# A change to a kernel

A Trainium2 kernel in Tile. Each change is traced through the code before it is run; then its result is given, and at the end why.

## The inputs

From the reference program:

~~~python
D_MODEL = 1024
BATCH = 1
SEQ = 2048
DEPTH = 1
N_HEADS = 16
N_KV_HEADS = 4
HEAD_DIM = 64
ATTN_WIDTH = N_HEADS * HEAD_DIM
KV_WIDTH = N_KV_HEADS * HEAD_DIM
WINDOW = 128
BLOCK = 128
REL_BUCKETS = 32
REL_MAX_DIST = 128
NEG_INF = -1e30
HYENA_WIDTH = 1024
HYENA_ORDER = 2
SHORT_CONV = 3
FILTER_EMB = 33
FILTER_HIDDEN = 64
DECAY_FAST = 0.3
DECAY_SLOW = 1.5
DECAY_TARGET = 1e-2
N_BRANCHES = 2
SPLIT_SIZES = (ATTN_WIDTH, KV_WIDTH, KV_WIDTH, ATTN_WIDTH,
               (HYENA_ORDER + 1) * HYENA_WIDTH, HYENA_WIDTH, N_BRANCHES * D_MODEL)
IN_COLS = ATTN_WIDTH + 2 * KV_WIDTH + ATTN_WIDTH + (HYENA_ORDER + 1) * HYENA_WIDTH + HYENA_WIDTH + N_BRANCHES * D_MODEL
DEEPNORM_ALPHA = (2 * DEPTH) ** 0.25
DEEPNORM_BETA = (8 * DEPTH) ** -0.25
LN_EPS = 1e-5
kernel_name = "hybrid_swa_hyena_deepnorm_encoder"
_drawn_inputs = setup_inputs
def setup_inputs(seed: int = 0) -> dict:
    key = jax.random.key(seed)
    ks = jax.random.split(key, 24)
    f32 = jnp.float32
    nrm = lambda k, shape, sc: jax.random.normal(k, shape, f32) * sc
    L_ = DEPTH
    C3 = (HYENA_ORDER + 1) * HYENA_WIDTH
    return {
        "x": nrm(ks[0], (BATCH, SEQ, D_MODEL), 1.0),
        "w_in": nrm(ks[1], (L_, D_MODEL, IN_COLS), D_MODEL ** -0.5),
        "rel_bias": nrm(ks[2], (REL_BUCKETS, N_HEADS), 0.5),
        "attn_sink": nrm(ks[3], (L_, N_HEADS), 0.5),
        "conv_w": nrm(ks[4], (L_, SHORT_CONV, C3), SHORT_CONV ** -0.5),
        "conv_b": nrm(ks[5], (L_, C3), 0.01),
        "filt_w1": nrm(ks[6], (L_, FILTER_EMB, FILTER_HIDDEN), FILTER_EMB ** -0.5),
        "filt_b1": nrm(ks[7], (L_, FILTER_HIDDEN), 0.1),
        "filt_w2": nrm(ks[8], (L_, FILTER_HIDDEN, FILTER_HIDDEN), FILTER_HIDDEN ** -0.5),
        "filt_b2": nrm(ks[9], (L_, FILTER_HIDDEN), 0.1),
        "filt_w3": nrm(ks[10], (L_, FILTER_HIDDEN, FILTER_HIDDEN), FILTER_HIDDEN ** -0.5),
        "filt_b3": nrm(ks[11], (L_, FILTER_HIDDEN), 0.1),
        "filt_w4": nrm(ks[12], (L_, FILTER_HIDDEN, 2 * HYENA_WIDTH), 0.05 * FILTER_HIDDEN ** -0.5),
        "filt_freq": 1.0 + nrm(ks[13], (L_, FILTER_HIDDEN), 0.05),
        "hyena_skip": nrm(ks[14], (L_, HYENA_WIDTH), 1.0),
        "w_branch_attn": nrm(ks[15], (L_, ATTN_WIDTH, D_MODEL), DEEPNORM_BETA * ATTN_WIDTH ** -0.5),
        "w_branch_hyena": nrm(ks[16], (L_, HYENA_WIDTH, D_MODEL), DEEPNORM_BETA * HYENA_WIDTH ** -0.5),
        "w_out": nrm(ks[17], (L_, D_MODEL, D_MODEL), DEEPNORM_BETA * D_MODEL ** -0.5),
        "ln_g": 1.0 + nrm(ks[18], (L_, D_MODEL), 0.01),
        "ln_b": nrm(ks[19], (L_, D_MODEL), 0.01),
    }
def setup_inputs(seed=0):
    import zlib
    import numpy as np
    out = dict(_drawn_inputs(seed))
    spreads = {}
    factors = {'rel_bias': 8.0,
     'attn_sink': 8.0,
     'conv_b': 31.504,
     'filt_b1': 8.0,
     'filt_b2': 7.515,
     'filt_b3': 7.564,
     'filt_freq': 8.0,
     'w_branch_attn': 4.906,
     'ln_g': 33.704,
     'ln_b': 32.981}
    for name, (base, spread) in spreads.items():
        noise = np.random.default_rng([zlib.crc32(name.encode()), seed]).standard_normal(out[name].shape)
        drawn = base * np.exp(spread * noise) if base else spread * noise
        out[name] = __import__('jax').numpy.asarray(drawn.astype(out[name].dtype))
    for name, factor in factors.items():
        out[name] = (out[name] * factor).astype(out[name].dtype)
    return out
~~~

## The kernel

This version passes the check below. Parts that the changes do not touch are left out, as marked.

~~~python
import math
from contextlib import ExitStack
import concourse.bass as bass
import concourse.tile as tile
from concourse import mybir
from concourse._compat import with_exitstack
F32 = mybir.dt.float32
F32R = mybir.dt.float32r
AF = mybir.ActivationFunctionType
ALU = mybir.AluOpType
AX = mybir.AxisListType
P = 128
S = 2048
D = 1024
NH = 16
NKV = 4
HD = 64
KT = 8
NCH = 4
CH = 512
NBLK = 16
T_Q, T_K, T_V, T_AG, T_HY, T_HG, T_BR = 0, 8, 10, 12, 20, 44, 52
FILL_N, FILL_A, FILL_GAP, FILL_B, AY = 4, 0.55, 0.09, 0.3, 6
W_RING = 5
PRE = 2
BR_AT = (range(6, 16, 2), range(0, 16, 2))
PARTS = ((0.5, 0.5, 1.0), (0.5, 0.5, 1.0))
BIGN = ("A11", "A12", "S2", "S1")
XOPS = ("A11", "A12", "S2", "S1", "S3", "A22", "S4")
XOP = dict(M1="A11", M2="A12", M3="S4", M4="A22", M5="S1", M6="S2", M7="S3")
WOP = dict(M1="B11", M2="B21", M3="B22", M4="T4", M5="T1", M6="T2", M7="T3")
TDEF = dict(T1=("B12", "B11"), T2=("B22", "T1"), T3=("B22", "B12"), T4=("B21", "T2"))
ACC = dict(M1=("Y", True), M2=("X", True), M3=("Z", False), M4=("Y", False), M5=("Z", True),
           M6=("Y", False), M7=("Y", False))
ALPHA = 2.0 ** 0.25
LN_EPS = 1e-5
MAGIC = 12582912.0
# ... lines 38 to 41 left out
def hybrid_layer_kernel(ctx: ExitStack, tc: tile.TileContext, a: dict, out: bass.AP):
    nc = tc.nc
    mm = nc.tensor.matmul
    def mmo(*args, **kw):
        tc.keep_in_program_order(nc.tensor.matmul(*args, **kw))
    def split(hi, lo, src, eng=None):
        nc.scalar.copy(out=hi, in_=src)
        return (eng or nc.vector).tensor_tensor(out=lo, in0=src, in1=hi.bitcast(F32), op=ALU.subtract)
    def raw_dma(o, i):
        nc.sync.dma_start(out=o.bitcast(F32), in_=i.bitcast(F32))
    dram = ctx.enter_context(tc.tile_pool(name="dram", bufs=1, space=bass.MemoryType.DRAM))
    const = ctx.enter_context(tc.tile_pool(name="const", bufs=1))
    ps = ctx.enter_context(tc.tile_pool(name="ps", bufs=1, space=bass.MemoryType.PSUM, reuse_waits="tile"))
# ... lines 55 to 57 left out
    def bank(k):
        if k in rota:
            turn[k] += 1
            k = rota[k][turn[k] % len(rota[k])]
        return ps.tile([P, CH], F32, name="ps_" + k, bufs=banks[k])
    zth_d = dram.tile([S, D], F32R, name="zth_d")
    ztl_d = dram.tile([S, D], F32R, name="ztl_d")
    xg_d = dram.tile([KT, P, S], F32R, name="xg_d")
    ag_d = dram.tile([KT, P, S], F32, name="ag_d")
    br_d = dram.tile([16, P, S], F32, name="br_d")
    ya_d = dram.tile([KT, P, S], F32R, name="ya_d")
    at_d = dram.tile([KT, P, S], F32, name="at_d")
    kk_d = dram.tile([NKV, P, S], F32R, name="kk_d")
    vv_d = dram.tile([NKV, P, NBLK, P], F32R, name="vv_d")
    zk_d = dram.tile([P, 32, 2, 2, CH], F32R, name="zk_d")
    gc_d = [dram.tile([P, 32, CH], F32R, name=f"gc_d{g}") for g in range(2)]
    s2_d = dram.tile([P, 32, 4, P], F32R, name="s2_d")
    ib_d = dram.tile([P, 2, 2, P], F32R, name="ib_d")
    yc_d = dram.tile([S, D], F32, name="yc_d")
    vec_d = dram.tile([NH, 512], F32, name="vec_d")
    rep_d = dram.tile([NH, P, 512], F32, name="rep_d")
    q_d = dram.tile([KT, P, S], F32R, name="q_d")
    xi_d = {n: dram.tile([P, 4, CH], F32R, name="xi_" + n) for n in XOPS}
    wi_d = {n: dram.tile([P, KT, D], F32R, name="i_" + n) for n in ("w_branch_attn", "w_out", "w_branch_hyena")}
    h_d = dram.tile([P, 64, 32], F32, name="h_d")
    ident = const.tile([P, P], F32, name="ident")
    sink = const.tile([P, NH], F32, name="sink")
    def transpose(o, i):
        return nc.tensor.transpose(out=o, in_=i, identity=ident)
    def transpose_o(o, i):
        tc.keep_in_program_order(transpose(o, i))
    def pool(name):
        return tc.tile_pool(name=name, bufs=1, reuse_waits="tile")
# ... lines 91 to 93 left out
    big = ctx.enter_context(tc.tile_pool(name="big", bufs=1, side="right", reuse_waits="tile"))
    def big_tiles(n):
        return tuple(big.tile([P, 4, CH], F32R, name=f"x{n}{p}") for p in "hl")
    def load_big(key, engs):
        wh, wl = [], []
        for i, n in enumerate(BIGN):
            h, l = big_tiles(n)
            raw_dma(l, wi_d[key][:, 2 * i:2 * i + 2].rearrange("p a (b c) -> p (a b) c", b=2))
            for k in range(4):
                split(h[:, k], l[:, k], l[:, k].bitcast(F32), engs[k % 2])
            for t, w in ((h, wh), (l, wl)):
                v = t.rearrange("p (a b) c -> p a (b c)", a=2)
                w += [v[:, 0], v[:, 1]]
        return wh, wl
    with p1:
        xpool = fx.enter_context(tc.tile_pool(name="xpool", bufs=1, side="right", reuse_waits="tile"))
        wpool = px.enter_context(tc.tile_pool(name="wpool", bufs=1, side="right", reuse_waits="tile"))
        edge = const.tile([P, 24, 2], F32, name="edge")
        gedge = const.tile([P, KT], F32, name="gedge")
        zedge = const.tile([P, KT], F32, name="zedge")
        cw = const.tile([P, 24, 4], F32, name="cw")
        def consts():
            nc.sync.dma_start(out=cw, in_=a["conv"])
            nc.sync.dma_start(out=ident, in_=a["ident"])
            nc.sync.dma_start(out=sink, in_=a["attn_sink"].partition_broadcast(P))
        xops, xparts = {}, {}
        def x_half():
            return xpool.tile([P, 2, CH], F32R, name="xq", bufs=12)
        def alloc_x():
            for n in XOPS:
                parts = [big_tiles(n)] if n in BIGN else [(x_half(), x_half()) for _ in range(2)]
                xparts[n] = parts
                xops[n] = [[t[i][:, k] for t in parts for k in range(4 // len(parts))] for i in range(2)]
        def w_raw():
            return wpool.tile([P, KT, P], F32, name="w_raw", bufs=3)
        def w_tmp():
            return wpool.tile([P, 4, P], F32, name="w_tmp", bufs=3)
        def load_x(p, c, k, dst):
            nc.sync.dma_start(out=dst, in_=a["xT"][:, 2 * p + c, k::4])
        def sums_x(k, r0, r1, tmp, engs):
            def op(i0, i1, f=ALU.subtract):
                o = tmp()
                nc.vector.tensor_tensor(out=o, in0=i0, in1=i1, op=f)
                return o
# ... lines 138 to 146 left out
        def split_x(n, k, e, src):
            h, l = xops[n]
            split(h[k], l[k], src, e)
        def sums_next(k):
            def tmp():
                return hyp[0].tile([P, CH], F32, name="xs", bufs=7)
            def op(o, i0, i1, f=ALU.subtract):
                nc.vector.tensor_tensor(out=o, in0=i0, in1=i1, op=f)
                return o
            def put(n, t):
                nc.sync.dma_start(out=xi_d[n][:, k].bitcast(F32), in_=t)
# ... lines 158 to 170 left out
        class Unit:
            def __init__(self, t0, t1, dst, done):
                self.t, self.dst, self.done = (t0, t1), dst, done
                self.raw, self.ops, self.tmp = None, {}, {}
            def load(self):
                if self.raw is None:
                    self.raw = [w_raw() for _ in range(2)]
                    for r, t in zip(self.raw, self.t):
                        nc.sync.dma_start(out=r, in_=a["w_in"][t])
            def src(self, n):
                if n[0] == "B":
                    return self.raw[int(n[2]) - 1][:, 4 * int(n[1]) - 4:4 * int(n[1])]
                if n not in self.tmp:
                    i0, i1 = (self.src(x) for x in TDEF[n])
                    self.tmp[n] = w_tmp()
                    w_sum[0].tensor_tensor(out=self.tmp[n], in0=i0, in1=i1, op=ALU.subtract)
                return self.tmp[n]
            def prep(self, m):
                self.load()
                v = self.src(WOP[m])
                h = wpool.tile([P, 4, P], F32R, name="w_h", bufs=W_RING)
                l = wpool.tile([P, 4, P], F32R, name="w_l", bufs=W_RING)
                last_split[:] = [split(h, l, v, nc.gpsimd)]
                self.ops[m] = h, l
# ... lines 195 to 237 left out
        def finish(u, m, o):
            def keep(n):
                u.tmp[n] = wpool.tile([P, CH], F32, name=n)
                nc.scalar.copy(out=u.tmp[n], in_=o)
            def add(ti, c, src, n):
                d = u.dst(ti, c)
                nc.vector.tensor_tensor(out=d, in0=src, in1=u.tmp.pop(n), op=ALU.add)
                u.done(ti, c, d)
# ... lines 246 to 260 left out
        def run(gen):
            for _ in gen:
                pass
        def write_z(tp, q, j):
            zh = hyp[0].tile([P, 4, P], F32R, name="zh", bufs=2)
            zl = hyp[0].tile([P, 4, P], F32R, name="zl", bufs=2)
            split(zh, zl, tp.rearrange("p (i c) -> p i c", i=4))
            for t_, d_ in ((zh, zth_d), (zl, ztl_d)):
                raw_dma(d_[q * CH:(q + 1) * CH, j * P:(j + 1) * P].rearrange("(i p) c -> p i c", p=P), t_)
# ... lines 270 to 272 left out
        def load_s1z(pl):
            s1z = pl.tile([P, 2, P], F32R, name="s1z")
            nc.gpsimd.dma_start(out=s1z, in_=a["c_s1z"])
            return s1z
        def z_pairs(fl, s1z, g, p0):
            gs = slice(g * CH, (g + 1) * CH)
            zt = fl.tile([P, 2, CH], F32R, name="zt", bufs=2)
# ... lines 280 to 283 left out
            for i in range(2):
# ... lines 285 to 287 left out
                zo = fl.tile([P, CH], F32, name="zo", bufs=2)
# ... lines 289 to 292 left out
        def hy_stage(p):
            base = 1024 * p
            with pool(f"hy{p}") as hy:
                hyp[0] = hy
                def raw(i):
                    t = hy.tile([P, 1026], F32, name="u", bufs=2) if i < 2 else \
                        hy.tile([P, 1025], F32, name="cv", bufs=3)
                    return t[:, 0:1024].rearrange("p (a c) -> p a c", a=2)
                def new_u(t):
                    u = hy.tile([P, 1026], F32, name="u", bufs=2)
                    if p == 0:
                        nc.gpsimd.memset(u[:, 0:2], 0.0)
                    else:
                        nc.gpsimd.tensor_copy(out=u[:, 0:2], in_=edge[:, t])
                    return u
                def conv(t, u):
                    y = hy.tile([P, 1025], F32, name="cv", bufs=3)
# ... lines 310 to 320 left out
                def z_unit(j):
                    ts, us, ys, cnt = (8 + j, 16 + j), {}, {}, [0, 0]
                    def dst(ti, c):
                        if ti not in us:
                            us[ti] = new_u(ts[ti])
                        return us[ti][:, 2 + c * CH:2 + c * CH + CH]
                    def done(ti, c, d):
# ... lines 328 to 343 left out
                        if p == 1 and j % 4 == 3:
                            tp = bank("b")
                            transpose(tp[0:4, 0:P], zedge[:, j - 3:j + 1])
                            zh = hy.tile([P, 4, P], F32R, name="zh", bufs=2)[0:4, 0]
                            zl = hy.tile([P, 4, P], F32R, name="zl", bufs=2)[0:4, 0]
# ... lines 349 to 364 left out
                def g_unit(j):
                    us, gs, x0, cnt = {}, {}, {}, [0, 0]
                    def dst(ti, c):
                        if ti == 0:
                            if 0 not in us:
                                us[0] = new_u(j)
                            return us[0][:, 2 + c * CH:2 + c * CH + CH]
                        gs[c] = hy.tile([P, CH], F32, name="gate", bufs=2)
                        return gs[c]
# ... lines 374 to 397 left out
                if p == 0:
# ... lines 399 to 413 left out
                    for k in range(4):
                        sums_x(k, r0[k], r1[k],
                               lambda: hy.tile([P, CH], F32, name="xs", bufs=7),
# ... lines 417 to 427 left out
        def ev_dst(pl):
            def dst(ti, c):
                return pl.tile([P, CH], F32, name="ev", bufs=2)
            return dst
        def store_unit(pl, t, d_, i, p, func=None):
            def done(ti, c, d):
                if func is not None:
                    nc.scalar.activation(out=d, in_=d, func=func)
                cc = 2 * p + c
                nc.sync.dma_start(out=d_[i + ti, :, cc * CH:(cc + 1) * CH].bitcast(F32), in_=d)
            return Unit(t, t + 1, ev_dst(pl), done)
        def k_unit(pl, p):
            def done(t, c, d):
                cc = 2 * p + c
                for h in range(2):
                    hr = slice(h * 64, h * 64 + 64)
                    ks = pl.tile([P, CH], F32R, name="ks", bufs=2)
                    nc.scalar.mul(out=ks[0:64], in_=d[hr], mul=0.125)
                    nc.vector.scalar_tensor_tensor(out=ks[64:128], in0=d[hr], scalar=0.125,
                                                   in1=ks[0:64].bitcast(F32), op0=ALU.mult, op1=ALU.subtract)
                    raw_dma(kk_d[2 * t + h, :, cc * CH:(cc + 1) * CH], ks)
            return Unit(T_K, T_K + 1, ev_dst(pl), done)
        def v_unit(pl, p):
            def done(t, c, d):
                cc = 2 * p + c
                tp = bank("c")
                for i in range(4):
                    transpose(tp[:, i * P:(i + 1) * P], d[:, i * P:(i + 1) * P])
                vs = pl.tile([P, 2, 4, 2, HD], F32R, name="vs")
                tpv = tp.rearrange("p (i h d) -> p h i d", i=4, h=2)
                for h in range(2):
                    split(vs[:, h, :, 0], vs[:, h, :, 1], tpv[:, h])
                    raw_dma(vv_d[2 * t + h, :, 4 * cc:4 * cc + 4], vs[:, h].rearrange("p i a d -> p i (a d)"))
            return Unit(T_V, T_V + 1, ev_dst(pl), done)
        def ag_units(pl, p, ts=range(0, KT, 2)):
            return [store_unit(pl, T_AG + t, ag_d, t, p, AF.Silu) for t in ts]
        def q_units(pl, p, ts=range(0, KT, 2)):
            return [store_unit(pl, T_Q + t, q_d, t, p) for t in ts]
        def br_units(pl, p, ts=range(0, 16, 2)):
            return [store_unit(pl, T_BR + t, br_d, t, p) for t in ts]
        def filter_mlp(fl):
            Hv = h_d.rearrange("p a b -> p (a b)")
            fv = fl.tile([P, 4], F32, name="fv")
            nc.sync.dma_start(out=fv, in_=a["filt_vec"])
            w1 = fl.tile([66, P], F32, name="w1")
            w2 = fl.tile([P, P], F32, name="w2")
            w3 = fl.tile([P, P], F32, name="w3")
# ... lines 475 to 477 left out
            for c in range(NCH):
                ft = fl.tile([66, CH], F32, name="ft", bufs=2)
                nc.sync.dma_start(out=ft, in_=a["feat"][:, c * CH:(c + 1) * CH])
                cur = ft
                for l, w in enumerate((w1, w2, w3)):
                    o = bank("a")
                    mm(o, w, cur, start=True, stop=True)
                    y = fl.tile([P, CH], F32, name="sy", bufs=2)
                    k = fl.tile([P, CH], F32, name="sk", bufs=2)
# ... lines 487 to 496 left out
                    if l < 2:
                        cur = fl.tile([P, CH], F32, name="sh", bufs=2)
                    else:
                        cur = fl.tile([P, CH], F32, name="H", bufs=2)
                    nc.scalar.activation(out=cur, in_=y, func=AF.Sin)
                nc.sync.dma_start(out=Hv[:, c * CH:(c + 1) * CH], in_=cur)
            rb = fl.tile([32, NH], F32, name="rb")
            nc.sync.dma_start(out=rb, in_=a["rel_bias"])
            oh = fl.tile([32, 512], F32, name="ft", bufs=2)
            nc.sync.dma_start(out=oh, in_=a["onehot"])
            mk = fl.tile([NH, 512], F32, name="sy", bufs=2)
# ... lines 508 to 510 left out
            vec = fl.tile([NH, 512], F32, name="sk", bufs=2)
# ... lines 512 to 515 left out
        def filter_setup(fl, wr):
            dl = fl.tile([P, D], F32, name="dl")
            nc.sync.dma_start(out=dl, in_=a["absdelta"].partition_broadcast(P))
            tn = fl.tile([P, 32], F32, name="tn")
            nc.sync.dma_start(out=tn, in_=a["tneg"])
            w4h = fl.tile([P, D], F32R, name="w4h")
            w4l = fl.tile([P, D], F32R, name="w4l")
            for g in range(2):
                gs = slice(g * CH, (g + 1) * CH)
                w4r = wr.tile([P, CH], F32, name="sy", bufs=2)
                nc.sync.dma_start(out=w4r, in_=a["filt_w4"][:, gs])
                split(w4h[:, gs], w4l[:, gs], w4r)
            s1k = fl.tile([P, 2, P], F32R, name="s1k")
            nc.gpsimd.dma_start(out=s1k, in_=a["c_s1k"])
            return dl, tn, w4h, w4l, s1k
        def filter_quads(fl, cs):
            dl, tn, w4h, w4l, s1k = cs
            def filt_quad(q):
                hs = fl.tile([P, 8, 64], F32, name="hs", bufs=2)
# ... lines 535 to 539 left out
                hh = fl.tile([P, 8, 64], F32R, name="hh")
                hl = fl.tile([P, 8, 64], F32R, name="hl")
                split(hh, hl, hs, nc.gpsimd)
                for i in range(4):
# ... lines 544 to 546 left out
                    for g in range(2):
# ... lines 548 to 552 left out
                        dc = fl.tile([P, CH], F32, name="dc", bufs=3)
                        nc.scalar.activation(out=dc, in_=dl[:, gs], func=AF.Exp, scale=tn[:, pr:pr + 1])
                        nc.vector.tensor_tensor(out=dc, in0=o, in1=dc, op=ALU.mult)
                        if pr == 0:
                            sk = fl.tile([P, CH], F32, name="ko", bufs=3)
                            nc.sync.dma_start(out=sk[0:1], in_=a["hyena_skip"][:, gs])
                            nc.vector.tensor_tensor(out=dc[0:1], in0=dc[0:1], in1=sk[0:1], op=ALU.add)
                        th = fl.tile([P, CH], F32R, name="th", bufs=3)
                        tl = fl.tile([P, CH], F32R, name="tl", bufs=3)
# ... lines 562 to 566 left out
                        ko = fl.tile([P, CH], F32, name="ko", bufs=3)
# ... lines 568 to 571 left out
        def attention(p, at, last=None):
            groups = (((0, 2), (3, 4), (5, 6)), ((7, 9), (10, 12), (13, 15)))[p]
            kvt = {}
            def load_kv(kv):
                kt, vt = [], {}
                for g, (b0, b1) in enumerate(groups):
                    k0, k1 = max(b0 - 1, 0), min(b1 + 1, NBLK - 1)
                    k_ = at.tile([P, (k1 - k0 + 1) * P], F32R, name=f"k{g}")
# ... lines 580 to 583 left out
                    v_ = at.tile([P, v1 - v0 + 1, P], F32R, name=f"v{g}")
# ... lines 585 to 593 left out
            def take(n):
                n = int(n) - taken[0]
                for _ in range(max(n, 0)):
                    next(fill, None)
                    taken[0] += 1
# ... lines 599 to 601 left out
            def setup(i):
# ... lines 603 to 606 left out
                W = (b1 - b0 + 1) * P
                tok = slice(b0 * P, b0 * P + W)
                if g == 0:
                    if qt % 2 == 0:
                        load_kv(qt // 2)
                    for h in range(2):
                        bias[2 * qt + h] = at.tile([P, 384], F32, name="bias", bufs=3)
                        nc.sync.dma_start(out=bias[2 * qt + h], in_=skew(rep_d, 2 * qt + h))
                qh = at.tile([P, 2, 384], F32R, name="qh", bufs=2)
                ql = at.tile([P, 2, 384], F32R, name="ql", bufs=2)
# ... lines 617 to 622 left out
                ag = at.tile([P, 384], F32, name="ag")
# ... lines 624 to 626 left out
            NS = len(steps)
            stages = [None] * NS
            def st_qk(s):
# ... lines 630 to 633 left out
                if n == c["b0"]:
                    c["ya"] = u["ya"] = at.tile([P, 384], F32, name="ya")
# ... lines 636 to 639 left out
                W = nk * P
# ... lines 641 to 651 left out
                for h in range(2):
                    sc = scs[h]
                    pb = at.tile([P, 386], F32, name="pb", bufs=4)
                    rm = at.tile([P, 4], F32, name="rm", bufs=6)
# ... lines 656 to 675 left out
            def st_tr(s):
# ... lines 677 to 679 left out
                for s0 in range(0, nk, 2):
# ... lines 681 to 687 left out
                    ph = at.tile([P, CH if s0 == 0 else 256], F32R, name=f"ph{s0}")
                    pl = at.tile([P, CH if s0 == 0 else 256], F32R, name=f"pl{s0}")
# ... lines 690 to 694 left out
            def st_pv(s):
# ... lines 696 to 711 left out
                tmp = at.tile([64, CH], F32, name="tmp")
# ... lines 713 to 720 left out
                if n == b1:
                    W = u["W"]
# ... lines 723 to 730 left out
                def part(x):
                    take(f0 + (total - f0) * min((s + PARTS[p][x]) / NS, 1.0))
# ... lines 733 to 782 left out
        with pool("kz1") as kz:
            g = stream(ag_units(kz, 1), mm)
            s1z = load_s1z(kz)
            for i in range(16):
                z_pairs(kz, s1z, 1, 2 * i)
                for _ in range(21):
                    next(g, None)
            run(g)
        def load_split(pl, src, engs):
            l = pl.tile([P, 2, CH], F32R, name="fl", bufs=4)
            h = pl.tile([P, 2, CH], F32R, name="fh", bufs=4)
            last_ld[:] = [nc.sync.dma_start(out=l.bitcast(F32), in_=src.bitcast(F32))]
            nc.scalar.copy(out=h, in_=l.bitcast(F32))
            for i, e in enumerate(engs):
                e.tensor_tensor(out=l[:, i], in0=l[:, i].bitcast(F32), in1=h[:, i].bitcast(F32),
                                op=ALU.subtract)
            return h, l
        mats = {}
        last_ld = []
        def mat_in(f):
            mats[f] = fa.tile([P, 4, P], F32R, name="mat", bufs=5)
            raw_dma(mats[f], s2_d[:, f])
        def fwd_in(n):
            f, g = divmod(n, 2)
            h, l = x_half(), x_half()
            last_ld[:] = [nc.sync.dma_start(out=l.bitcast(F32), in_=zk_d[:, f, g].bitcast(F32))]
            nc.scalar.copy(out=h, in_=l.bitcast(F32))
            for i, e in enumerate((nc.gpsimd if f % 2 else nc.vector, nc.gpsimd)):
                e.tensor_tensor(out=l[:, i], in0=l[:, i].bitcast(F32), in1=h[:, i].bitcast(F32), op=ALU.subtract)
            ins[n] = h, l
        def fwd(n, hl):
            f = n // 2
            h, l = hl
            m = mats[f]
            kp, zp = bank("f"), bank("f")
            for i, o in ((1, kp), (0, zp)):
                mmo(o, m[:, 0], h[:, i], start=True, stop=False)
                mmo(o, m[:, 1], h[:, i], start=False, stop=False)
                mmo(o, m[:, 0], l[:, i], start=False, stop=True)
            k = fa.tile([P, CH], F32, name="ka", bufs=2)
            nc.scalar.copy(out=k, in_=kp)
            t1 = fa.tile([P, CH], F32, name="t1", bufs=3)
            t2 = fa.tile([P, CH], F32, name="t2", bufs=3)
            lo_, hi_ = slice(0, 64), slice(64, 128)
            nc.vector.tensor_tensor(out=t1[lo_], in0=zp[lo_], in1=k[lo_], op=ALU.mult)
            nc.vector.scalar_tensor_tensor(out=t2[lo_], in0=zp[hi_], scalar=-1.0, in1=k[hi_],
                                           op0=ALU.mult, op1=ALU.mult)
            nc.vector.tensor_tensor(out=t1[hi_], in0=zp[lo_], in1=k[hi_], op=ALU.mult)
            nc.vector.tensor_tensor(out=t2[hi_], in0=zp[hi_], in1=k[lo_], op=ALU.mult)
            nc.gpsimd.tensor_tensor(out=t1, in0=t1, in1=t2, op=ALU.add)
            yh = fa.tile([P, CH], F32R, name="yh", bufs=4)
            yl = fa.tile([P, CH], F32R, name="yl", bufs=4)
            split(yh, yl, t1)
            return yh, yl
        def inv_a(n, y):
            f, g = divmod(n, 2)
            yh, yl = y
            m = mats[f]
            o = bank("b")
            mmo(o, m[:, 2], yh, start=True, stop=False)
            mmo(o, m[:, 3], yh, start=False, stop=False)
            mmo(o, m[:, 2], yl, start=False, stop=True)
            go = ff.tile([P, CH], F32, name="go", bufs=4)
            nc.scalar.copy(out=go, in_=o)
            nc.sync.dma_start(out=gc_d[g][:, f].bitcast(F32), in_=go)
        fa = None
        ff = None
        wa = []
        ins, ys = {}, {}
        def enter_fft(i):
            nonlocal fa
            if i == 0:
                px.close()
                fa = fx.enter_context(tc.tile_pool(name="fa", bufs=1, side="right", reuse_waits="tile"))
                mat_in(0)
                for n in range(PRE):
                    fwd_in(n)
                wa[:] = load_big("w_branch_attn", (nc.vector, nc.gpsimd))
            else:
                ys[i - 1] = fwd(i - 1, ins.pop(i - 1))
                fft_next(i - 1)
        def fft_next(n):
            f = n // 2
            if n + PRE < 64:
                fwd_in(n + PRE)
            if n % 2 and f + 1 < 32:
                mat_in(f + 1)
        with pool("at1") as at:
            attention(1, at, enter_fft)
    with ExitStack() as p2:
        def load_hyena(pl):
            wh = pl.tile([P, KT, D], F32R, name="b0")
            wl = pl.tile([P, KT, D], F32R, name="b1")
            yield [wh[:, k] for k in range(KT)], [wl[:, k] for k in range(KT)]
            for k in range(KT):
                raw_dma(wl[:, k], wi_d["w_branch_hyena"][:, k])
                for n in range(2):
                    ns = slice(n * CH, (n + 1) * CH)
                    split(wh[:, k, ns], wl[:, k, ns], wl[:, k, ns].bitcast(F32))
                yield
        def branch(wh, wl, yh, yl, dt_, o):
            ds = slice(dt_ * P, (dt_ + 1) * P)
            for k in range(KT):
                mm(o, wh[k][:, ds], yh[:, k], start=k == 0, stop=False)
                mm(o, wh[k][:, ds], yl[:, k], start=False, stop=False)
                mm(o, wl[k][:, ds], yh[:, k], start=False, stop=k == KT - 1)
        with pool("ff") as ff_:
            ff = ff_
            yc_v = yc_d.rearrange("(n m) c -> m n c", m=64)
            def inv_in(fb, n):
                q, g = divmod(n, 2)
                return load_split(fb, gc_d[g][8 * q:8 * q + 8].rearrange("(h a) f c -> (a f) h c", h=2),
                                  (nc.vector, nc.gpsimd))
            def inv_b(fb, n, hl):
                q, g = divmod(n, 2)
                h, l = hl
                o = bank("a")
                for hf in range(2):
                    mmo(o, ib[:, hf, 0], h[:, hf], start=hf == 0, stop=False)
                    mmo(o, ib[:, hf, 1], h[:, hf], start=False, stop=False)
                    mmo(o, ib[:, hf, 0], l[:, hf], start=False, stop=hf == 1)
                go = ff.tile([P, CH], F32, name="go", bufs=4)
                nc.scalar.copy(out=go, in_=o)
                nc.sync.dma_start(out=yc_v[4 * q:4 * q + 4, :, g * CH:(g + 1) * CH], in_=go)
            def ay_in(c, k):
                yl = ff.tile([P, 2, 256], F32R, name="ayl", bufs=AY)
                yh = ff.tile([P, 2, 256], F32R, name="ayh", bufs=AY)
                nc.sync.dma_start(out=yl.bitcast(F32),
                                  in_=ya_d[k:k + 2, :, c * 256:c * 256 + 256].rearrange("k p c -> p k c").bitcast(F32))
                split(yh, yl, yl.bitcast(F32), nc.gpsimd)
                return yh, yl
            def attn_out():
                nxt = [ay_in(0, k) for k in range(0, KT, 2)]
                for c in range(8):
                    cs = slice(c * 256, c * 256 + 256)
                    ys, nxt = nxt, []
                    for d in range(0, KT, 2):
                        g = ff.tile([P, 2, 256], F32, name="ga", bufs=2)
                        os = [bank("mm")[:, 0:256] for _ in range(2)]
                        for kp in range(4):
                            for i, o in enumerate(os):
                                ds = slice((d + i) * P, (d + i + 1) * P)
                                for k in (2 * kp, 2 * kp + 1):
                                    yh, yl = (t[:, k % 2] for t in ys[kp])
                                    mmo(o, wah[k][:, ds], yh, start=k == 0, stop=False)
                                    mmo(o, wah[k][:, ds], yl, start=False, stop=False)
                                    mmo(o, wal[k][:, ds], yh, start=False, stop=k == KT - 1)
                                if kp == 3:
                                    nc.any.tensor_copy(out=g[:, i], in_=o)
                                    if i == 1:
                                        nc.sync.dma_start(out=at_d[d:d + 2, :, cs].rearrange("k p c -> p k c"), in_=g)
                                yield
                            if c < 7 and d == KT - 2:
                                nxt.append(ay_in(c + 1, 2 * kp))
            fill = attn_out()
            drained = [0]
            def drain(frac):
                while drained[0] < frac * 256:
                    next(fill, None)
                    drained[0] += 1
            wah, wal = wa
            ib = ff.tile([P, 2, 2, P], F32R, name="ib")
            raw_dma(ib, ib_d)
            LAG = 3
            for n in range(2, 64 + LAG):
                if n < 64:
                    ys[n] = fwd(n, ins.pop(n))
                    fft_next(n)
                    drain((n - FILL_N) * FILL_A / (63 - FILL_N))
                if n >= LAG:
                    inv_a(n - LAG, ys.pop(n - LAG))
                    drain((n - FILL_N + 0.5) * FILL_A / (63 - FILL_N))
            fx.close()
            bigh = ctx.enter_context(tc.tile_pool(name="bigh", bufs=1, side="right", reuse_waits="tile"))
            with pool("fb") as fb:
                ins = {n: inv_in(fb, n) for n in range(3)}
                drain(FILL_A + FILL_GAP)
                wb = load_hyena(bigh)
                wbh, wbl = next(wb)
                for n in range(32):
                    if n % 4 == 3:
                        with tc.issue_after(last_ld[0].ins):
                            next(wb, None)
                    inv_b(fb, n, ins.pop(n))
                    if n + 3 < 32:
                        ins[n + 3] = inv_in(fb, n + 3)
                    drain(FILL_A + FILL_GAP + n * FILL_B / 31)
            fo0 = ctx.enter_context(tc.tile_pool(name="fo0", bufs=1, side="right", reuse_waits="tile"))
            def prep(c, bk="c"):
                cs = slice(c * 256, c * 256 + 256)
                yh = fo0.tile([P, KT, 256], F32R, name="yh", bufs=2)
                yl = fo0.tile([P, KT, 256], F32R, name="yl", bufs=2)
                for n in range(2):
                    ks = slice(n * 4, n * 4 + 4)
                    yc = [fo0.tile([P, CH], F32, name="yc", bufs=3) for i in range(2)]
                    for i in range(2):
                        r0 = c * 256 + i * P
                        nc.sync.dma_start(out=yc[i], in_=yc_d[r0:r0 + P, n * CH:(n + 1) * CH])
                    last_ld[:] = [nc.sync.dma_start(out=yl[:, ks].bitcast(F32),
                                                    in_=xg_d[ks, :, cs].rearrange("k p c -> p k c").bitcast(F32))]
                    for kk in range(4):
                        k = n * 4 + kk
                        tp = bank(bk)[:, 0:256]
                        for i in range(2):
                            transpose(tp[:, i * P:(i + 1) * P], yc[i][:, kk * P:(kk + 1) * P])
                        y = fo0.tile([P, 256], F32, name="yp", bufs=2)
                        nc.vector.tensor_tensor(out=y, in0=tp, in1=yl[:, k].bitcast(F32), op=ALU.mult)
                        split(yh[:, k], yl[:, k], y)
                return yh, yl
            nxt = prep(0, "b")
            drain(1.0)
            with tc.issue_after(last_ld[0].ins):
                woh, wol = load_big("w_out", (nc.gpsimd, nc.vector))
        with pool("fo") as fo:
            lng = fo.tile([P, D], F32, name="lng")
            lnb = fo.tile([P, D], F32, name="lnb")
            nc.sync.dma_start(out=lng, in_=a["ln_g"].partition_broadcast(P))
            nc.sync.dma_start(out=lnb, in_=a["ln_b"].partition_broadcast(P))
            eps = fo.tile([P, 1], F32, name="eps")
            nc.vector.memset(eps, LN_EPS)
            br_v = br_d.rearrange("(t d) p s -> p d t s", t=2)
            for c in range(8):
                cs = slice(c * 256, c * 256 + 256)
                yh, yl = nxt
                if c < 7:
                    nxt = prep(c + 1)
                mh = fo.tile([P, KT, 256], F32R, name="mh")
                ml = fo.tile([P, KT, 256], F32R, name="ml")
                for d in range(KT):
                    o = bank("mm")[:, 0:256]
                    branch(wbh, wbl, yh, yl, d, o)
                    g = fo.tile([P, 2, 256], F32, name="ga", bufs=2)
                    nc.sync.dma_start(out=g, in_=br_v[:, d, :, cs])
                    ar = fo.tile([P, 256], F32, name="ar", bufs=2)
# ... lines 1017 to 1022 left out
                for i in range(2):
                    ts = slice(i * P, (i + 1) * P)
                    row = c * 256 + i * P
                    xr = fo.tile([P, D], F32, name="xr", bufs=2)
                    nc.sync.dma_start(out=xr, in_=a["x"][row:row + P])
                    st = fo.tile([P, 2, 6], F32, name="st", bufs=2)
                    mv = fo.tile([P, 2], F32, name="mv", bufs=2)
                    sd = fo.tile([P, 1], F32, name="sd", bufs=2)
# ... lines 1031 to 1048 left out
def skew(rep, h):
    v = rep[h]
    return bass.AP(tensor=v.tensor, offset=v.offset + 127, ap=[[511, P], [1, 384]])
def _round_r(v):
    import numpy as np
    b = np.ascontiguousarray(v, np.float32).view(np.uint32).astype(np.uint64)
    b = (b + 0x7FF + ((b >> 12) & 1)) & 0xFFFFF000
    return b.astype(np.uint32).view(np.float32)
def _pair(m):
    import numpy as np
    hi = _round_r(m.astype(np.float32))
    lo = _round_r((m - hi.astype(np.float64)).astype(np.float32))
    return hi, lo
def _t5_bucket(rel):
    import numpy as np
    half, max_exact = 16, 8
    ret = (rel > 0).astype(np.int32) * half
    n = np.abs(rel)
    n_safe = np.maximum(n, 1).astype(np.float32)
    large = max_exact + (np.log(n_safe / max_exact) / math.log(128 / max_exact)
                         * (half - max_exact)).astype(np.int32)
    large = np.minimum(large, half - 1)
    return (ret + np.where(n < max_exact, n, large)).astype(np.int32)
# ... lines 1072 to 1162 left out
    def bd(w):
        w = np.asarray(w)[0]
        o = np.zeros((2 * w.shape[0], P), w.dtype)
        o[:w.shape[0], :64] = w
        o[w.shape[0]:, 64:] = w
        return o
# ... lines 1169 to 1180 left out
def kernel(**inputs):
# ... lines 1182 to 1186 left out
    for name, v in arrays.items():
        feeds[f"in_{name}_dram"] = v
        aps[name] = nc.dram_tensor(f"in_{name}_dram", v.shape, mybir.dt.from_np(v.dtype),
                                   kind="ExternalInput").ap()
    out = nc.dram_tensor("out_0_dram", (S, D), F32, kind="ExternalOutput").ap()
# ... lines 1192 to 1196 left out
~~~

## The check

Each version is built for the chip and then run in the instruction-level simulator with its race detector on. The run must end, and the outputs must be finite and agree with the reference within bounds. A version can fail by a data race, a semaphore race, a deadlock, NaN or inf, wrong values, a read of memory that it has not written, or a refusal by the build. The simulator fills memory that was never written with NaN and refuses most reads of bytes that still belong to an earlier tile. Tile gives a tile its slot at its first write; tiles of one tag take their slots in the order in which the code first writes them, while other ready work may be reordered; a deadlock over slots is found when the kernel is built.

## Change 1, to the kernel above

~~~diff
--- before.py
+++ after.py
@@ -23,6 +23,7 @@
 FILL_N, FILL_A, FILL_GAP, FILL_B, AY = 4, 0.55, 0.09, 0.3, 6
 W_RING = 5
 PRE = 2
+FILL_0 = 0.05
 BR_AT = (range(6, 16, 2), range(0, 16, 2))
 PARTS = ((0.5, 0.5, 1.0), (0.5, 0.5, 1.0))
 BIGN = ("A11", "A12", "S2", "S1")
@@ -95,16 +96,19 @@
     def big_tiles(n):
         return tuple(big.tile([P, 4, CH], F32R, name=f"x{n}{p}") for p in "hl")
     def load_big(key, engs):
-        wh, wl = [], []
+        wh, wl, ts = [], [], []
         for i, n in enumerate(BIGN):
             h, l = big_tiles(n)
             raw_dma(l, wi_d[key][:, 2 * i:2 * i + 2].rearrange("p a (b c) -> p (a b) c", b=2))
-            for k in range(4):
-                split(h[:, k], l[:, k], l[:, k].bitcast(F32), engs[k % 2])
+            ts.append((h, l))
             for t, w in ((h, wh), (l, wl)):
                 v = t.rearrange("p (a b) c -> p a (b c)", a=2)
                 w += [v[:, 0], v[:, 1]]
-        return wh, wl
+        yield wh, wl
+        for h, l in ts:
+            for k in range(4):
+                split(h[:, k], l[:, k], l[:, k].bitcast(F32), engs[k % 2])
+            yield
     with p1:
         xpool = fx.enter_context(tc.tile_pool(name="xpool", bufs=1, side="right", reuse_waits="tile"))
         wpool = px.enter_context(tc.tile_pool(name="wpool", bufs=1, side="right", reuse_waits="tile"))
@@ -800,7 +804,7 @@
         mats = {}
         last_ld = []
         def mat_in(f):
-            mats[f] = fa.tile([P, 4, P], F32R, name="mat", bufs=5)
+            mats[f] = fa.tile([P, 4, P], F32R, name="mat", bufs=4)
             raw_dma(mats[f], s2_d[:, f])
         def fwd_in(n):
             f, g = divmod(n, 2)
@@ -854,19 +858,74 @@
             if i == 0:
                 px.close()
                 fa = fx.enter_context(tc.tile_pool(name="fa", bufs=1, side="right", reuse_waits="tile"))
-                mat_in(0)
+                t = x_half().rearrange("p a (b c) -> p (a b) c", c=P)
+                raw_dma(t, s2_d[:, 0:2].rearrange("p f m c -> p (f m) c"))
+                mats[0], mats[1] = t[:, 0:4], t[:, 4:8]
                 for n in range(PRE):
                     fwd_in(n)
-                wa[:] = load_big("w_branch_attn", (nc.vector, nc.gpsimd))
+                wa.append(load_big("w_branch_attn", (nc.vector, nc.gpsimd)))
+                wa.append(next(wa[0]))
+                ay_first()
             else:
                 ys[i - 1] = fwd(i - 1, ins.pop(i - 1))
                 fft_next(i - 1)
+                for _ in wa[0]:
+                    pass
+                drain(i * FILL_0)
         def fft_next(n):
             f = n // 2
             if n + PRE < 64:
                 fwd_in(n + PRE)
-            if n % 2 and f + 1 < 32:
+            if n % 2 and 1 <= f < 31:
                 mat_in(f + 1)
+        def ay_in(c, k):
+            yl = ff.tile([P, 2, 256], F32R, name="ayl", bufs=AY)
+            yh = ff.tile([P, 2, 256], F32R, name="ayh", bufs=AY)
+            nc.sync.dma_start(out=yl.bitcast(F32),
+                              in_=ya_d[k:k + 2, :, c * 256:c * 256 + 256].rearrange("k p c -> p k c").bitcast(F32))
+            split(yh, yl, yl.bitcast(F32), nc.gpsimd)
+            return yh, yl
+        def ay_first():
+            for i in range(2):
+                h, l = (x_half().rearrange("p a (b c) -> p (a b) c", c=256) for _ in range(2))
+                raw_dma(l, ya_d[4 * i:4 * i + 4, :, 0:256].rearrange("k p c -> p k c"))
+                for j in range(2):
+                    js = slice(2 * j, 2 * j + 2)
+                    split(h[:, js], l[:, js], l[:, js].bitcast(F32), nc.gpsimd)
+                    ay.append((h[:, js], l[:, js]))
+        def attn_out():
+            wah, wal = wa[1]
+            nxt = ay
+            for c in range(8):
+                cs = slice(c * 256, c * 256 + 256)
+                ys, nxt = nxt, []
+                for d in range(0, KT, 2):
+                    g = None
+                    os = [bank("mm")[:, 0:256] for _ in range(2)]
+                    for kp in range(4):
+                        for i, o in enumerate(os):
+                            ds = slice((d + i) * P, (d + i + 1) * P)
+                            for k in (2 * kp, 2 * kp + 1):
+                                yh, yl = (t[:, k % 2] for t in ys[kp])
+                                mmo(o, wah[k][:, ds], yh, start=k == 0, stop=False)
+                                mmo(o, wah[k][:, ds], yl, start=False, stop=False)
+                                mmo(o, wal[k][:, ds], yh, start=False, stop=k == KT - 1)
+                            if kp == 3:
+                                if g is None:
+                                    g = (ff if c else fa).tile([P, 2, 256], F32, name="ga", bufs=2)
+                                nc.any.tensor_copy(out=g[:, i], in_=o)
+                                if i == 1:
+                                    nc.sync.dma_start(out=at_d[d:d + 2, :, cs].rearrange("k p c -> p k c"), in_=g)
+                            yield
+                        if c < 7 and d == KT - 2:
+                            nxt.append(ay_in(c + 1, 2 * kp))
+        ay = []
+        fill = attn_out()
+        drained = [0]
+        def drain(frac):
+            while drained[0] < frac * 256:
+                next(fill, None)
+                drained[0] += 1
         with pool("at1") as at:
             attention(1, at, enter_fft)
     with ExitStack() as p2:
@@ -904,43 +963,6 @@
                 go = ff.tile([P, CH], F32, name="go", bufs=4)
                 nc.scalar.copy(out=go, in_=o)
                 nc.sync.dma_start(out=yc_v[4 * q:4 * q + 4, :, g * CH:(g + 1) * CH], in_=go)
-            def ay_in(c, k):
-                yl = ff.tile([P, 2, 256], F32R, name="ayl", bufs=AY)
-                yh = ff.tile([P, 2, 256], F32R, name="ayh", bufs=AY)
-                nc.sync.dma_start(out=yl.bitcast(F32),
-                                  in_=ya_d[k:k + 2, :, c * 256:c * 256 + 256].rearrange("k p c -> p k c").bitcast(F32))
-                split(yh, yl, yl.bitcast(F32), nc.gpsimd)
-                return yh, yl
-            def attn_out():
-                nxt = [ay_in(0, k) for k in range(0, KT, 2)]
-                for c in range(8):
-                    cs = slice(c * 256, c * 256 + 256)
-                    ys, nxt = nxt, []
-                    for d in range(0, KT, 2):
-                        g = ff.tile([P, 2, 256], F32, name="ga", bufs=2)
-                        os = [bank("mm")[:, 0:256] for _ in range(2)]
-                        for kp in range(4):
-                            for i, o in enumerate(os):
-                                ds = slice((d + i) * P, (d + i + 1) * P)
-                                for k in (2 * kp, 2 * kp + 1):
-                                    yh, yl = (t[:, k % 2] for t in ys[kp])
-                                    mmo(o, wah[k][:, ds], yh, start=k == 0, stop=False)
-                                    mmo(o, wah[k][:, ds], yl, start=False, stop=False)
-                                    mmo(o, wal[k][:, ds], yh, start=False, stop=k == KT - 1)
-                                if kp == 3:
-                                    nc.any.tensor_copy(out=g[:, i], in_=o)
-                                    if i == 1:
-                                        nc.sync.dma_start(out=at_d[d:d + 2, :, cs].rearrange("k p c -> p k c"), in_=g)
-                                yield
-                            if c < 7 and d == KT - 2:
-                                nxt.append(ay_in(c + 1, 2 * kp))
-            fill = attn_out()
-            drained = [0]
-            def drain(frac):
-                while drained[0] < frac * 256:
-                    next(fill, None)
-                    drained[0] += 1
-            wah, wal = wa
             ib = ff.tile([P, 2, 2, P], F32R, name="ib")
             raw_dma(ib, ib_d)
             LAG = 3
@@ -948,10 +970,10 @@
                 if n < 64:
                     ys[n] = fwd(n, ins.pop(n))
                     fft_next(n)
-                    drain((n - FILL_N) * FILL_A / (63 - FILL_N))
+                    drain(2 * FILL_0 + (n - FILL_N) * (FILL_A - 2 * FILL_0) / (63 - FILL_N))
                 if n >= LAG:
                     inv_a(n - LAG, ys.pop(n - LAG))
-                    drain((n - FILL_N + 0.5) * FILL_A / (63 - FILL_N))
+                    drain(2 * FILL_0 + (n - FILL_N + 0.5) * (FILL_A - 2 * FILL_0) / (63 - FILL_N))
             fx.close()
             bigh = ctx.enter_context(tc.tile_pool(name="bigh", bufs=1, side="right", reuse_waits="tile"))
             with pool("fb") as fb:
@@ -992,7 +1014,10 @@
             nxt = prep(0, "b")
             drain(1.0)
             with tc.issue_after(last_ld[0].ins):
-                woh, wol = load_big("w_out", (nc.gpsimd, nc.vector))
+                wo = load_big("w_out", (nc.gpsimd, nc.vector))
+                woh, wol = next(wo)
+                for _ in wo:
+                    pass
         with pool("fo") as fo:
             lng = fo.tile([P, D], F32, name="lng")
             lnb = fo.tile([P, D], F32, name="lnb")
~~~

### Trace

1. The diff in order.
   - `FILL_0 = 0.05` is new.
   - `load_big` becomes a generator: four raw DMAs and the views, a yield, then the splits.
   - `mat` goes from 5 slots to 4. `mats[0]` and `mats[1]` become halves of one `xq` tile.
   - `enter_fft(0)` adds `ay_first` (four `xq` tiles). `enter_fft(1)` runs the splits. Calls 1 and 2 drain the fill.
   - `fft_next` skips f=0.
   - `attn_out` moves earlier. Its `ga` comes from `fa` when c=0 and from `ff` otherwise.
   - The drain fractions in the n loop change. `w_out` uses the generator and exhausts it.

2. Does anything read `wah` before it is split? `wa.append(load_big(...))` followed by `wa.append(next(wa[0]))` issues the four DMAs into the `l` tiles and gives `wa[1] = (wh, wl)`. In call 1, `for _ in wa[0]: pass` runs 16 splits over k=0..3 of each tile. Each writes `h` and replaces `l` by the difference. `drain(i * FILL_0)` stands after that, so the first matmul in the fill is traced after both writers. In call 2 the generator is already exhausted. For `w_out`, all splits run inside the same `issue_after` block. The tags are distinct (`xA11h`, `xA11l` and so on), so delaying the first write of `h` cannot invert the order within a tag. This closes.

3. Is `ff` used while it is still None? The loop starts at `range(2, 64 + LAG)`, so calls 0, 1 and 2 are the ones that must leave `ys[0]`, `ys[1]` and `ins` 2 and 3.
   - Call 1 drains while drained < 12.8, giving 13 nexts.
   - Call 2 drains while drained < 25.6, giving 26 in total.
   - One d takes 4 x 2 = 8 yields, so 24 yields cover d=0, 2, 4. Yields 25 and 26 are d=6, kp=0, i=0 and i=1.
   - `nxt.append(ay_in(c + 1, 2 * kp))` stands after yield 26 and runs on next 27.

   That next comes in the n loop, after `ff = ff_`. The margin is exactly one step, but it holds.

4. When does next 27 occur, and is `fa` still open for c=0? At n=4 the fraction is 0.10, or 25.6, so nothing is added. At n=4 with the half step it is 0.1038, or 26.6, so next 27 runs there. Yields 31 and 32 need a fraction above about 0.12, near n=7. The last `fa` use for `ga` (c=0, d=6) is therefore long before `fx.close()`. The fraction still reaches `FILL_A` at n=63, and `drain(1.0)` still makes 256 nexts = 8 x 32.

5. Shapes. `x_half` is [128,2,512].
   - With c=P it becomes [128,8,128]. `s2_d[:, 0:2]` rearranged is also [128,8,128]. `t[:, 0:4]` is matrix set f=0 and `t[:, 4:8]` is f=1.
   - With c=256 it becomes [128,4,256]. `ya_d[4i:4i+4, :, 0:256]` gives [128,4,256].
   - The pairs appended are k = (0,1), (2,3), (4,5), (6,7), and `ys[kp]` with `k % 2` picks correctly.

   The gpsimd subtract has only SBUF operands, and the ScalarE copy is legal.

6. Who writes `ya_d[:, :, 0:256]`? These are blocks 0 and 1. The groups for p=0 cover blocks 0..6 and those for p=1 cover 7..15, so the earlier pass wrote them. `ya_d` is a tracked DRAM tile, so the load waits. The c=1.. loads happen after `attention(1, ...)`. This closes.

7. Can `xq` run out of 12 slots?
   - Call 0 takes 1 (`t`) + 4 (`fwd_in` 0, 1) + 4 (`ay_first`) = 9. `fwd_in(2)` makes 11, and `fwd_in(3)` asks for numbers 12 and 13.
   - `t` is held until `inv_a(3)` at n=6, which needs `fwd(3)`. If number 13 had to take `t`'s slot, this would be a cycle.
   - Slots come from a pool of free ones, and the pair of `fwd_in(0)` is free after `fwd(0)`, which is traced earlier. Long-lived tiles are 1 + 4 = 5 and running pairs take 4, at most 6 with one draining. That is 11 of 12.
   - The `ay` tiles depend on fill matmuls, the last of them fed only in the n loop, but they are counted in the 11. No cycle forms.

8. Can 4 `mat` slots deadlock? `mat_in(2)` now comes at n=3. At n=2f+1, f+1 is loaded while `inv_a(2f-2)` still needs f-1. Live are f-1, f and f+1, three of four. The last `mat_in` has f=30, loading 31. Every f in 2..31 is loaded once and 0, 1 come from `t`.

9. SBUF during `at1`, in bytes per partition.
   - `big` 8 x 8192 = 65536; `xq` 12 x 4096 = 49152.
   - `fa`: mat 8192, ka 4096, t1 6144, t2 6144, yh 8192, yl 8192, ga 4096 = 45056 (43008 before).
   - const: 512 + 64 + 192 + 32 + 32 + 384 = 1216.
   - `at`: k 2560 + 2560 + 2048 = 7168; v 5120 (blocks 6..9, 10..12 and 13..15); bias 4608; qh and ql 12288; ag 1536; ya 1536; pb 6176; rm 96; ph and pl 6144; tmp 2048; ev 4096; sum 50816.

   The total is 211776 against about 208 KiB, leaving about 1,000 before small padding. It fits by what is printed. The v range and some of `load_kv` and `setup` are left out.

10. PSUM. Draining 13 nexts in call 1 leaves two `mm` tiles open across an attention step. Would attention need them? The bank table and the matmul lines of `st_qk`, `st_tr` and `st_pv` are left out and are not guessed at. `px.close()` in call 0 ends the weight stream's pool, so no later stream takes `mm`. `fwd` and `inv_a` name "f" and "b" and already ran beside open `mm` groups in the loop. Each group keeps its own bank and its own `start=k == 0`, so another group's start does not clear its bits.

11. The `ga` tile is now made at the first copy, kp=3 with i=0. Both halves are written before the DMA at i=1, and `g = None` resets for each d. Two slots suffice.

12. Weighing. No certain fault appears. The riskiest new access is the early fill through `ay_in` and `ff`, closed by the yield standing before `nxt.append(...)` at count 26. The `xq` cycle is closed by slots being taken from the free ones. The residual doubt is about 1 KiB of SBUF margin and the unseen bank table. The forecast is a pass.

Verdict before the run: it passes the check (chance of passing: 77 in 100).

### Result

The version passed the check.

## Why change 1 passed

A near version read memory that it had not written, or went out of bounds:

~~~text
RuntimeError: Attempt to read data for sbuf tensor xS2h_19654 (id: 3812) accessed memory that's potentially conflicting with
  - xS2h_10052 (line 97, id: 1995)
~~~

From that version to this one:

~~~diff
--- before.py
+++ after.py
@@ -870,6 +870,6 @@
                 ys[i - 1] = fwd(i - 1, ins.pop(i - 1))
                 fft_next(i - 1)
-                next(wa[0])
-                next(wa[0])
+                for _ in wa[0]:
+                    pass
                 drain(i * FILL_0)
         def fft_next(n):
~~~

The delicate place is the first early fill. In call 1, `drain(i * FILL_0)` gives `0.05 * 256 = 12.8`, so 13 nexts. Each `d` takes eight, so the first group already runs `k` from 0 to 7 and reads all four pairs of big tiles. `BIGN` gives two `k` per name: `A11` holds 0 and 1, `A12` 2 and 3, `S2` 4 and 5, `S1` 6 and 7.

The line that keeps it right is `for _ in wa[0]:` with `pass`. It runs all 16 splits before the drain, so every `h` has a writer traced before its reader and every `l` is already the difference.

The near version had `next(wa[0])` twice there. After the setup yield, those two steps split only `A11` and `A12`. The fifth next (`kp=2`, `i=0`) then multiplies with `wah[4]`, a view of the `S2` `h` tile, whose split came only in call 2. The message names this tag: `xS2h_19654` conflicts with `xS2h_10052`, an earlier tile of the same name. That call 1's fifth next is the exact read is likely, since the message names no instruction.

The deciding rule comes from the check: a tile gets its slot at its first write, and most reads of bytes that still belong to an earlier tile are refused, this one among them. Tile cannot order a read behind a write traced later.

The trace in hindsight. The forecast was right. Step 2 decided it: `for _ in wa[0]: pass` "runs 16 splits" before the drain, which is what the near version lacked. Step 12 ranked the `ff` access at count 26 as riskiest. That access is sound, but the near failure lay in step 2's place.

Recounted: 13 and 26 nexts, 27 first reached at n=4, 11 of 12 `xq`, three of four `mat`, 211776 bytes with about 1,000 spare.

Step 9 rested on left-out lines for the `v` range. Step 10 rested on the unseen bank table and on a guess that no later `stream` takes "mm". The pass settles, for the build and simulator, that the space fits and that the slots and banks do not block. The chip was not run.

To carry over. When an operand's preparation is split into generator steps and its consumer is moved earlier, count which tiles the steps have written before the consumer's first advance, and which tiles that advance reads.
